# A change to a kernel

A Trainium2 kernel in Tile for eight cores. Each change is traced through the code before it is run; then its result is given, and at the end why.

## The inputs

From the reference program:

~~~python
D_MODEL = 1024
BATCH = 1
SEQ = 1024
DEPTH = 1
N_MIXERS = 2
CHUNK = 64
NORM_EPS = 1e-6
ML_HEADS = 4
ML_QK_DIM = D_MODEL // (2 * ML_HEADS)
ML_V_DIM = D_MODEL // ML_HEADS
ML_QK_WIDTH = ML_HEADS * ML_QK_DIM
ML_V_WIDTH = ML_HEADS * ML_V_DIM
ML_PROJ = 2 * ML_QK_WIDTH + 2 * ML_V_WIDTH + 2 * ML_HEADS
ML_GATE_CAP = 15.0
GDN_K_HEADS = 8
GDN_V_HEADS = 16
GDN_HEAD_DIM = 128
GDN_KEY_WIDTH = GDN_K_HEADS * GDN_HEAD_DIM
GDN_VAL_WIDTH = GDN_V_HEADS * GDN_HEAD_DIM
GDN_CONV_DIM = 2 * GDN_KEY_WIDTH + GDN_VAL_WIDTH
GDN_CONV_WIDTH = 4
GDN_PROJ = GDN_CONV_DIM + GDN_VAL_WIDTH + 2 * GDN_V_HEADS
D_FF = ((8 * D_MODEL + 3 * 256 - 1) // (3 * 256)) * 256
N_ML_LAYERS = (DEPTH + N_MIXERS - 1) // N_MIXERS
N_GDN_LAYERS = DEPTH // N_MIXERS
kernel_name = 'hybrid_mlstm_gdn_adaln_block'
_drawn_inputs = setup_float32
def setup_float32(seed: int = 0) -> dict:
    key = jax.random.key(0)
    ks = jax.random.split(key, 20)
    f32 = jnp.float32
    def nrm(k, shape, scale):
        return jax.random.normal(k, shape, f32) * scale
    x = nrm(ks[0], (BATCH, SEQ, D_MODEL), 1.0)
    c = nrm(ks[1], (BATCH, D_MODEL), 1.0)
    ada_w = nrm(ks[2], (DEPTH, D_MODEL, 6 * D_MODEL), 0.5 * D_MODEL ** -0.5)
    ada_b = nrm(ks[3], (DEPTH, 6 * D_MODEL), 0.02)
    ml_w_in = nrm(ks[4], (N_ML_LAYERS, D_MODEL, ML_PROJ), D_MODEL ** -0.5)
    i_bias = nrm(ks[5], (N_ML_LAYERS, ML_HEADS), 0.1)
    f_bias = jnp.linspace(3.0, 6.0, ML_HEADS, dtype=f32)[None, :] + nrm(ks[6], (N_ML_LAYERS, ML_HEADS), 0.1)
    ml_b_if = jnp.concatenate([i_bias, f_bias], axis=-1)
    ml_norm_w = 1.0 + nrm(ks[7], (N_ML_LAYERS, ML_V_WIDTH), 0.02)
    ml_w_out = nrm(ks[8], (N_ML_LAYERS, ML_V_WIDTH, D_MODEL), ML_V_WIDTH ** -0.5)
    gdn_w_in = nrm(ks[9], (N_GDN_LAYERS, D_MODEL, GDN_PROJ), D_MODEL ** -0.5)
    gdn_conv_w = nrm(ks[10], (N_GDN_LAYERS, GDN_CONV_WIDTH, GDN_CONV_DIM), GDN_CONV_WIDTH ** -0.5)
    gdn_a_log = jnp.log(jax.random.uniform(ks[11], (N_GDN_LAYERS, GDN_V_HEADS), f32, 1.0, 16.0))
    dt = jnp.exp(jax.random.uniform(ks[12], (N_GDN_LAYERS, GDN_V_HEADS), f32,
                                    math.log(1e-3), math.log(1e-1)))
    gdn_dt_bias = dt + jnp.log(-jnp.expm1(-dt))
    gdn_norm_w = 1.0 + nrm(ks[13], (N_GDN_LAYERS, GDN_HEAD_DIM), 0.02)
    gdn_w_out = nrm(ks[14], (N_GDN_LAYERS, GDN_VAL_WIDTH, D_MODEL), GDN_VAL_WIDTH ** -0.5)
    ffn_w_gate_up = nrm(ks[15], (DEPTH, D_MODEL, 2 * D_FF), D_MODEL ** -0.5)
    ffn_w_down = nrm(ks[16], (DEPTH, D_FF, D_MODEL), D_FF ** -0.5)
    final_norm_w = 1.0 + nrm(ks[17], (D_MODEL,), 0.02)
    return {'x': x, 'c': c, 'ada_w': ada_w, 'ada_b': ada_b,
            'ml_w_in': ml_w_in, 'ml_b_if': ml_b_if, 'ml_norm_w': ml_norm_w, 'ml_w_out': ml_w_out,
            'gdn_w_in': gdn_w_in, 'gdn_conv_w': gdn_conv_w, 'gdn_a_log': gdn_a_log,
            'gdn_dt_bias': gdn_dt_bias, 'gdn_norm_w': gdn_norm_w, 'gdn_w_out': gdn_w_out,
            'ffn_w_gate_up': ffn_w_gate_up, 'ffn_w_down': ffn_w_down, 'final_norm_w': final_norm_w}
def setup_float32(seed=0):
    import zlib
    import numpy as np
    out = dict(_drawn_inputs(seed))
    spreads = {}
    factors = {}
    for name, (base, spread) in spreads.items():
        noise = np.random.default_rng([zlib.crc32(name.encode()), seed]).standard_normal(out[name].shape)
        drawn = base * np.exp(spread * noise) if base else spread * noise
        out[name] = jnp.asarray(drawn.astype(out[name].dtype))
    for name, factor in factors.items():
        out[name] = (out[name] * factor).astype(out[name].dtype)
    return out
def setup_inputs():
    return {k: jnp.asarray(v).astype(jnp.bfloat16) for k, v in setup_float32(0).items()}
~~~

## The kernel

This version passes the check below. Lines that stand in the diff are not repeated here, as marked.

~~~python
import concourse.bass as bass
import concourse.tile as tile
from concourse import mybir
from concourse.libnrt import PhysicalAddress, get_dma_mask_from_physical, logical_to_physical_core_id
from concourse.masks import make_identity, make_upper_triangular
from concourse.kernels.custom_comms.mesh import tile_mesh_allgather_device, tile_mesh_alltoall_device
from concourse.kernels.custom_comms.operand import DstId, remote_transfer
AF = mybir.ActivationFunctionType
OP = mybir.AluOpType
F32 = mybir.dt.float32
BF = mybir.dt.bfloat16
AX = mybir.AxisListType
ALL = ("core_a", "core_b", "hbm")
GROUPS = [list(range(8))]
P = 128
KT = 8
EPS = 1e-6
FF = 2816
FH = FF // 2
NJ = FH // P
EARLY = ("ada", "wq", "wk", "wv", "M", "cmg", "qT", "kT", "Ed", "v_sb", "so", "zeros", "xn", "wg")
def input_shard_spec():
    return {
        "ada_w": (None, ALL, None),
        "c": (None, ALL),
    }
def route(arm, rank):
    lg = arm.logical % 128
    src = arm.pa.phys
    dst = logical_to_physical_core_id(lg - lg % 8 + rank, arm.node_id_4 & 1, trn_type="TRN2")
    pa = PhysicalAddress.from_phys(dst)
    mask = get_dma_mask_from_physical(src, dst)
    return DstId(rid=pa.rid, pnc=pa.pnc), mask
def after(tc, ins, other, sync=True):
# ... lines 35 to 43 stand in the diff
            after(self.tc, load, one, sync=False)
        if self.load is not None:
            after(self.tc, load, self.load, sync=False)
        self.load, self.since = load, []
# ... lines 48 to 58 stand in the diff
    def __call__(self, out, in_, hold=None):
        ins = self.tc.nc.sync.dma_start(out, in_)
        if self.last is not None:
            after(self.tc, ins, self.last, sync=False)
        if hold is not None:
            after(self.tc, ins, hold)
        self.last = ins
        return ins
def kernel(tc, ins, outs):
    nc = tc.nc
# ... lines 69 to 80 stand in the diff
            return (pool or (early if name in EARLY or name.startswith("pt") or name.startswith("hT") else const)).tile(
                shape, dt, name=name)
        ada = T_([P, 6144], BF, "ada")
        ccol = T_([P, 1], BF, "ccol")
        load(ada[:, 0:2048], ins["ada_w"][0][:, 0:2048])
        nc.scalar.dma_start(ccol[:], ins["c"].rearrange("o p -> p o"))
        pid = nc.sync.partition_id()
        hd = pid // 2
        fh = (pid % 2) * FH
        xown = T_([P, 1024], BF, "xown")
        load(xown[:], x[bass.ds(pid * 128, 128), :])
        wg = T_([P, KT, 8], BF, "wg")
        nc.scalar.dma_start(wg[:], w_in[:, :, 3072:3080])
        adab = T_([56, P], BF, "adab")
        load(adab[0:48, :], ins["ada_b"][0].rearrange("(c p) -> c p", p=P))
# ... lines 96 to 106 stand in the diff
            else:
# ... lines 108 to 172 stand in the diff
                                   scale=sc1[:, k:k + 1])
# ... lines 174 to 180 stand in the diff
            incs = [cc.remote_dma_broadcast_einops(hT[c][:].rearrange("p r k t -> p r (k t)"),
                                                   hc[c][:].rearrange("p k t -> p (k t)"),
                                                   remote_sem=cc.sems[c], repeat="R p f -> S p R f")
# ... lines 184 to 234 stand in the diff
        wgu = T_([P, KT, 2, FH], BF, "wgu")
        wd = T_([P, NJ, 1024], BF, "wd")
        load(wv[:, :, 0:128], w_in[:, :, bass.ds(pid * 128 + 1024, 128)], gcol_done)
        load(wv[:, :, 128:256], w_in[:, :, bass.ds(pid * 128 + 2048, 128)])
        load(ada[:, 2048:4096], ins["ada_w"][0][:, 2048:4096])
        load(ada[:, 4096:6144], ins["ada_w"][0][:, 4096:6144])
        wosrc = ins["ml_w_out"][0].rearrange("(k p) n -> p k n", p=P)
        gsrc = ins["ffn_w_gate_up"][0].rearrange("(k p) (g n) -> p k g n", p=P, g=2)
        dsrc = ins["ffn_w_down"][0]
        for q in range(4):
            load(wout[:, 2 * q:2 * q + 2, :], wosrc[:, 2 * q:2 * q + 2, :])
        load(fnw[:], ins["final_norm_w"][:].partition_broadcast(P))
        bulk = []
        for j0, w in ((0, 6 * P), (6 * P, 5 * P)):
            for k in range(KT):
                bulk.append((wgu[:, k, :, j0:j0 + w], gsrc[:, k, :, bass.ds(fh + j0, w)]))
        for j in range(NJ):
            bulk.append((wd[:, j, :], dsrc[bass.ds(fh + j * P, P), :]))
        def load_bulk(n, hold=None):
# ... lines 254 to 292 stand in the diff
        M = T_([P, 1024], F32, "M")
        cmg = T_([P, 8, P], F32, "cmg")
        nc.gpsimd.tensor_tensor(cmg[:, 0:4, :], cmask[:].unsqueeze(1).to_broadcast([P, 4, P]),
# ... lines 296 to 307 stand in the diff
        def scores(hf, js):
            for j in js:
# ... lines 310 to 441 stand in the diff
            with tc.collective(replica_groups=GROUPS, shared_outs=[d for d, _ in moves], sems=len(moves),
                               alternate_barrier_sems=True) as cc:
                for arm in tc.SwitchCoreId([mybir.EngineType.Pool], n=128):
                    to, mask = route(arm, arm.logical % 8 ^ 1)
                    assert mask == 0xFFFF
                    for q, (dst, src) in enumerate(moves):
                        cc.remote_dma_fused([remote_transfer(dst_ids=[to], dma_engine_mask=mask,
                                                             remote_sem=cc.sems[q].sem, src=src, dst=dst)])
                for q, (dst, _) in enumerate(moves):
                    cc.wait_inc(cc.sems[q], 16, acquire=[dst])
        to_partner([(h2T[c][:, 1, :, :], h2T[c][:, 0, :, :]) for c in range(2)])
        actT = T_([P, NJ, 256], BF, "actT", late)
        pgs = {}
        def gate_up(j, part):
# ... lines 456 to 467 stand in the diff
                    pgs[j] = psa.tile([P, 2, 256], F32, name="pg", tag="a")
                gate_up(j, part)
        for j in range(3):
            prod = product(j)
        load_bulk(NJ, prod)
        gate_row(grow[1], ms2[:, 24:32], "g2")
        for j in range(3, NJ):
            pgs[j] = psa.tile([P, 2, 256], F32, name="pg", tag="a")
            gate_up(j, slice(0, 2))
            product(j)
        act.table("natural_log_exp_and_others")
# ... lines 479 to 511 stand in the diff
        finish(1)
# ... lines 513 to 522 stand in the diff
        with tc.collective(replica_groups=GROUPS, shared_outs=[og[:]], sems=14, alternate_barrier_sems=True) as cc:
            for arm in tc.SwitchCoreId([mybir.EngineType.Pool], n=256):
                rank = arm.logical % 8
                if rank:
                    to, mask = route(arm, 0)
                    assert bin(mask).count("1") == (16 if rank < 4 else 8)
                    for h in range(2):
                        cc.remote_dma_fused([remote_transfer(dst_ids=[to], dma_engine_mask=mask,
                                                             remote_sem=cc.sems[7 * h + rank - 1].sem,
                                                             src=of[:, h, :], dst=og[:, rank - 1, h, :])])
                else:
                    cc.wait_entry_barrier(synchronizes=[og[:]])
                    for q in range(14):
                        r, h = q % 7, q // 7
                        cc.wait_inc(cc.sems[q], 16 if r < 3 else 8, acquire=[og[:, r, h, :]])
# ... lines 538 to 542 stand in the diff
~~~

## The check

Each version is built for the chip and then run in the instruction-level simulator with its race detector on. The run must end, and the outputs must be finite and agree with the reference within bounds. A version can fail by a data race, a semaphore race, a deadlock, NaN or inf, wrong values, a read of memory that it has not written, or a refusal by the build. The simulator fills memory that was never written with NaN and refuses most reads of bytes that still belong to an earlier tile. Tile gives a tile its slot at its first write; tiles of one tag take their slots in the order in which the code first writes them, while other ready work may be reordered; a deadlock over slots is found when the kernel is built.

## Change 1, to the kernel above

~~~diff
--- before.py
+++ after.py
@@ -35,9 +35,21 @@
     cls = mybir.DependencyClass.Sync if sync else mybir.DependencyClass.NoSync
     tc.add_manual_dep(ins.ins, other.ins.name, mybir.DependencyInfo(cls, mybir.DependencyReason.DATA),
                       reason="order")
-class Scalar:
+class Ordered:
+    def __init__(self, tc, eng):
+        self.tc, self.eng, self.ordered, self.last = tc, eng, False, None
+    def _run(self, ins):
+        if self.ordered and self.last is not None:
+            after(self.tc, ins, self.last, sync=False)
+        self.last = ins
+        return ins
+    def __getattr__(self, name):
+        fn = getattr(self.eng, name)
+        return lambda *a, **k: self._run(fn(*a, **k))
+class Scalar(Ordered):
     def __init__(self, tc):
-        self.tc, self.eng, self.load, self.since = tc, tc.nc.scalar, None, []
+        super().__init__(tc, tc.nc.scalar)
+        self.load, self.since = None, []
     def table(self, name):
         load = self.eng.preload_act_table_set(name)
         for one in self.since:
@@ -48,11 +60,7 @@
     def _run(self, ins):
         after(self.tc, ins, self.load, sync=False)
         self.since.append(ins)
-        return ins
-    def activation(self, *a, **k):
-        return self._run(self.eng.activation(*a, **k))
-    def copy(self, *a, **k):
-        return self._run(self.eng.copy(*a, **k))
+        return super()._run(ins)
 class Loads:
     def __init__(self, tc):
         self.tc, self.last = tc, None
@@ -69,12 +77,15 @@
     out = outs[0]
     x = ins["x"][0]
     act = Scalar(tc)
+    ve = Ordered(tc, nc.vector)
+    pe = Ordered(tc, nc.tensor)
     load = Loads(tc)
     w_in = ins["ml_w_in"][0].rearrange("(k p) n -> p k n", p=P)
     with tc.tile_pool(name="const", bufs=1) as const, \
          tc.tile_pool(name="work", bufs=2) as work, \
          tc.psum_pool(name="psa", bufs=4) as psa, \
-         tc.psum_pool(name="psw", bufs=2) as psw:
+         tc.tile_pool(name="ework", bufs=4) as ework, \
+         tc.psum_pool(name="psw", bufs=4) as psw:
         early_cm = tc.tile_pool(name="early", bufs=1)
         early = early_cm.__enter__()
         def T_(shape, dt, name, pool=None):
@@ -96,11 +107,14 @@
         load(adab[48:56, :], ins["ml_norm_w"][0].rearrange("(c p) -> c p", p=P))
         bif = T_([P, 8], BF, "bif")
         load(bif[:], ins["ml_b_if"][:].partition_broadcast(P))
+        wq = T_([P, KT, P], BF, "wq")
+        wk = T_([P, KT, P], BF, "wk")
+        load(wq[:], w_in[:, :, bass.ds(hd * 128, 128)])
         idb = T_([P, P], BF, "idb")
         make_identity(nc, idb[:])
         act.table("natural_log_exp_and_others")
         epsc = T_([P, 1], F32, "epsc")
-        nc.vector.memset(epsc[:], EPS)
+        ve.memset(epsc[:], EPS)
         def rsqrt(o, i, bias=None):
             if bias is None:
                 act.activation(o, i, AF.Ln)
@@ -108,65 +122,62 @@
                 act.activation(o, i, AF.Ln, bias=bias)
             act.activation(o, o, AF.Exp, scale=-0.5)
         cc_ = T_([P, 1], F32, "cc_")
-        nc.vector.tensor_scalar(cc_[:], ccol[:], -1.0, 80.0, OP.mult, OP.min)
+        ve.tensor_scalar(cc_[:], ccol[:], -1.0, 80.0, OP.mult, OP.min)
         ce = T_([P, 1], F32, "ce")
         act.activation(ce[:], cc_[:], AF.Exp)
-        nc.vector.tensor_scalar(ce[:], ce[:], 1.0, None, OP.add)
-        nc.vector.reciprocal(ce[:], ce[:])
+        ve.tensor_scalar(ce[:], ce[:], 1.0, None, OP.add)
+        ve.reciprocal(ce[:], ce[:])
         cact = T_([P, 1], BF, "cact")
-        nc.vector.tensor_tensor(cact[:], ccol[:], ce[:], OP.mult)
+        ve.tensor_tensor(cact[:], ccol[:], ce[:], OP.mult)
         def mod_part(lo, hi):
             n = hi - lo
             mps = psa.tile([P, n], F32, name=f"mps{lo}", tag="a")
             for q in range(n):
-                nc.tensor.matmul(mps[:, q:q + 1], ada[:, (lo + q) * P:(lo + q + 1) * P], cact[:],
+                pe.matmul(mps[:, q:q + 1], ada[:, (lo + q) * P:(lo + q + 1) * P], cact[:],
                                  start=True, stop=True)
             mp = T_([P, n], F32, f"mp{lo}")
-            mp_done = nc.vector.tensor_copy(mp[:], mps[:])
+            mp_done = ve.tensor_copy(mp[:], mps[:])
             mod_part.last = mp_done
             mall = T_([P, 8, n], F32, f"mall{lo}")
             tile_mesh_allgather_device(tc, mall[:], mp[:], "R p f -> S p R f", replica_groups=GROUPS)
             return mall
         def mod_sum(mall, lo, hi):
             ms = T_([P, hi - lo], F32, f"ms{lo}")
-            nc.vector.tensor_reduce(ms[:], mall[:].rearrange("p r f -> p f r"), AX.X, OP.add)
-            nc.vector.tensor_tensor(ms[:], ms[:], bcol[:, lo:hi], OP.add)
+            ve.tensor_reduce(ms[:], mall[:].rearrange("p r f -> p f r"), AX.X, OP.add)
+            ve.tensor_tensor(ms[:], ms[:], bcol[:, lo:hi], OP.add)
             return ms
         mall1 = mod_part(0, 16)
-        wq = T_([P, KT, P], BF, "wq")
-        wk = T_([P, KT, P], BF, "wk")
-        load(wq[:], w_in[:, :, bass.ds(hd * 128, 128)], mod_part.last)
-        load(wk[:], w_in[:, :, bass.ds(hd * 128 + 512, 128)])
+        load(wk[:], w_in[:, :, bass.ds(hd * 128 + 512, 128)], mod_part.last)
         bps = psa.tile([P, 56], BF, name="bps", tag="a")
-        nc.tensor.transpose(bps[:], adab[:], idb[:56, :56])
+        pe.transpose(bps[:], adab[:], idb[:56, :56])
         bcol = T_([P, 56], F32, "bcol")
-        nc.vector.tensor_copy(bcol[:], bps[:])
+        ve.tensor_copy(bcol[:], bps[:])
         sq = work.tile([P, 1024], BF, name="sq")
         r1 = T_([P, 1], F32, "r1")
         act.activation(sq[:], xown[:], AF.Square, scale=1.0 / 32.0, accum_out=r1[:])
         rsqrt(r1[:], r1[:], epsc[:])
         xn = T_([P, 1024], BF, "xn")
-        nc.vector.tensor_scalar(xn[:], xown[:], r1[:], None, OP.mult)
+        ve.tensor_scalar(xn[:], xown[:], r1[:], None, OP.mult)
         tps = [psa.tile([P, 4, P], BF, name=f"tp{c}", tag="a") for c in range(2)]
         for q in range(KT):
             k = (0, 2, 1, 3)[q // 2] * 2 + q % 2
-            nc.tensor.transpose(tps[k // 2 % 2][:, k // 4 * 2 + k % 2, :], xn[:, k * P:(k + 1) * P], idb[:])
+            pe.transpose(tps[k // 2 % 2][:, k // 4 * 2 + k % 2, :], xn[:, k * P:(k + 1) * P], idb[:])
         def warm(n, src):
             junk = psa.tile([P, 256], F32, name="junk", tag="a")
             for _ in range(n):
-                nc.tensor.matmul(junk[:, 0:src.free_size()], idb[:], src, start=True, stop=True)
+                pe.matmul(junk[:, 0:src.free_size()], idb[:], src, start=True, stop=True)
         warm(14, xn[:, 0:256])
         ms1 = mod_sum(mall1, 0, 16)
         sh1 = ms1[:, 0:8]
         sc1 = T_([P, 8], F32, "sc1")
-        nc.vector.tensor_scalar(sc1[:], ms1[:, 8:16], 1.0, None, OP.add)
+        ve.tensor_scalar(sc1[:], ms1[:, 8:16], 1.0, None, OP.add)
         hc = [T_([P, 2, P], BF, f"hc{c}") for c in range(4)]
         hT = [T_([P, 8, 2, P], BF, f"hT{c}") for c in range(4)]
         for c in range(4):
             for k2 in range(2):
                 k = 2 * c + k2
                 if c % 2 == 0:
-                    nc.vector.tensor_scalar(hc[c][:, k2, :], tps[0][:, c + k2, :], sc1[:, k:k + 1], sh1[:, k:k + 1],
+                    ve.tensor_scalar(hc[c][:, k2, :], tps[0][:, c + k2, :], sc1[:, k:k + 1], sh1[:, k:k + 1],
                                             OP.mult, OP.add)
                 else:
                     act.activation(hc[c][:, k2, :], tps[1][:, c - 1 + k2, :], AF.Identity, bias=sh1[:, k:k + 1],
@@ -174,7 +185,7 @@
         triu = T_([P, P], F32, "triu")
         make_upper_triangular(nc, triu[:])
         onesf = T_([P, P], F32, "onesf")
-        nc.vector.memset(onesf[:], 1.0)
+        ve.memset(onesf[:], 1.0)
         mg = T_([P, 8, 3], F32, "mg")
         ga = T_([P, 8, 3], F32, "ga")
         with tc.collective(replica_groups=GROUPS, shared_outs=[t[:] for t in hT] + [ga[:]], sems=5) as cc:
@@ -184,51 +195,50 @@
                     for c in range(4)]
             for c in range(4):
                 cc.wait_inc(cc.sems[c], incs[c], acquire=[hT[c][:]])
-            qp = psw.tile([P, 1024], F32, name="qp", tag="w")
-            kp = psw.tile([P, 1024], F32, name="kp", tag="w")
+            qp = [psw.tile([P, 512], F32, name="qp", tag="w") for _ in range(2)]
+            kp = [psw.tile([P, 512], F32, name="kp", tag="w") for _ in range(2)]
             def project(ks):
                 for k in ks:
                     for w, ps in ((wq, qp), (wk, kp)):
                         for hf in range(2):
-                            mm = nc.tensor.matmul(ps[:, hf * 512:(hf + 1) * 512], w[:, k, :],
+                            mm = pe.matmul(ps[hf][:], w[:, k, :],
                                                   hT[k // 2][:, 4 * hf:4 * hf + 4, k % 2, :],
                                                   start=(k == 0), stop=(k == KT - 1))
                 return mm
             gp = psa.tile([P, 8], F32, name="gp", tag="a")
             for k in range(KT):
-                nc.tensor.matmul(gp[:], hc[k // 2][:, k % 2, :], wg[:, k, :], start=(k == 0), stop=(k == KT - 1))
+                pe.matmul(gp[:], hc[k // 2][:, k % 2, :], wg[:, k, :], start=(k == 0), stop=(k == KT - 1))
             z = T_([P, 8], F32, "z")
-            nc.vector.tensor_tensor(z[:], gp[:], bif[:], OP.add)
-            nc.vector.tensor_scalar(z[:], z[:], 2.0 / 15.0, 80.0, OP.mult, OP.min)
+            ve.tensor_tensor(z[:], gp[:], bif[:], OP.add)
+            ve.tensor_scalar(z[:], z[:], 2.0 / 15.0, 80.0, OP.mult, OP.min)
             act.activation(z[:], z[:], AF.Exp)
-            nc.vector.tensor_scalar(z[:], z[:], 1.0, None, OP.add)
-            nc.vector.reciprocal(z[:], z[:])
-            nc.vector.tensor_scalar(z[:], z[:], -30.0, 15.0, OP.mult, OP.add)
+            ve.tensor_scalar(z[:], z[:], 1.0, None, OP.add)
+            ve.reciprocal(z[:], z[:])
+            ve.tensor_scalar(z[:], z[:], -30.0, 15.0, OP.mult, OP.add)
             L = T_([P, 4], F32, "L")
             act.activation(L[:], z[:, 4:8], AF.Exp, scale=-1.0)
             act.activation(L[:], L[:], AF.Ln, bias=1.0)
-            qk_first = project((0, 1))
+            pe.ordered = True
+            project((0, 1))
             lp = psa.tile([P, 2, 4], F32, name="lp", tag="a")
-            mm = nc.tensor.matmul(lp[:, 0, :], triu[:], L[:], start=True, stop=True)
-            after(tc, mm, qk_first, sync=False)
-            nc.tensor.matmul(lp[:, 1, :], onesf[:], L[:], start=True, stop=True)
+            pe.matmul(lp[:, 0, :], triu[:], L[:], start=True, stop=True)
+            pe.matmul(lp[:, 1, :], onesf[:], L[:], start=True, stop=True)
             mgv = mg[:].rearrange("p (h i) c -> p h i c", i=2)
             for i in range(2):
-                nc.vector.tensor_copy(mgv[:, :, i, 1], lp[:, 0, :])
-                nc.vector.tensor_copy(mgv[:, :, i, 2], lp[:, 1, :])
-                mg_done = nc.vector.tensor_tensor(mgv[:, :, i, 0], z[:, 0:4], mgv[:, :, i, 1], OP.add)
+                ve.tensor_copy(mgv[:, :, i, 1], lp[:, 0, :])
+                ve.tensor_copy(mgv[:, :, i, 2], lp[:, 1, :])
+                mg_done = ve.tensor_tensor(mgv[:, :, i, 0], z[:, 0:4], mgv[:, :, i, 1], OP.add)
             ig = cc.remote_dma_broadcast_einops(ga[:], mg[:], remote_sem=cc.sems[4], rearrange="R p S t -> S p R t")
             cc.wait_inc(cc.sems[4], ig, acquire=[ga[:]])
-            project(range(2, KT))
         zeros = T_([P, 512], F32, "zeros")
         nc.gpsimd.memset(zeros[:], 0.0)
         off = T_([P, 9], F32, "off")
-        nc.vector.memset(off[:, 0:1], 0.0)
-        nc.vector.tensor_tensor_scan(off[:, 1:9], zeros[:, 0:8], ga[:, :, 2], 0.0, OP.add, OP.add)
+        ve.memset(off[:, 0:1], 0.0)
+        ve.tensor_tensor_scan(off[:, 1:9], zeros[:, 0:8], ga[:, :, 2], 0.0, OP.add, OP.add)
         gcol = T_([P, 8], F32, "gcol")
-        gcol_done = nc.vector.tensor_tensor(gcol[:], ga[:, :, 0], off[:, 0:8], OP.add)
+        gcol_done = ve.tensor_tensor(gcol[:], ga[:, :, 0], off[:, 0:8], OP.add)
         em = T_([P, 8], F32, "em")
-        nc.vector.tensor_tensor(em[:], ga[:, :, 1], off[:, 0:8], OP.add)
+        ve.tensor_tensor(em[:], ga[:, :, 1], off[:, 0:8], OP.add)
         wv = T_([P, KT, 256], BF, "wv")
         wout = T_([P, KT, 1024], BF, "wout")
         fnw = T_([P, 1024], BF, "fnw")
@@ -254,39 +264,31 @@
             for q in range(n):
                 load(*bulk.pop(0), hold if q == 0 else None)
         load_bulk(6)
-        qT = T_([P, 1024], BF, "qT")
-        kT = T_([P, 1024], BF, "kT")
-        for hf in range(2):
-            sl = slice(hf * 512, (hf + 1) * 512)
-            act.activation(qT[:, sl], qp[:, sl], AF.Copy, scale=128.0 ** -0.5)
-            after(tc, nc.vector.tensor_copy(kT[:, sl], kp[:, sl]), gcol_done, sync=False)
         v_sb = T_([P, 8, 129], BF, "v_sb")
         nc.gpsimd.memset(v_sb[:, :, 128:129], 1.0)
         so = T_([P, 8, P], BF, "so")
-        s_last = [None]
         def vo(b2):
             ps = psa.tile([P, 2, 256], F32, name="vps", tag="a")
             for i in range(2):
                 b = 2 * b2 + i
                 for k in range(KT):
-                    mm = nc.tensor.matmul(ps[:, i, :], hT[k // 2][:, b, k % 2, :], wv[:, k, :],
-                                          start=(k == 0), stop=(k == KT - 1))
-                    if b == 0 and k == 0:
-                        after(tc, mm, s_last[0], sync=False)
-            nc.vector.tensor_copy(v_sb[:, 2 * b2:2 * b2 + 2, 0:128], ps[:, :, 0:128])
+                    pe.matmul(ps[:, i, :], hT[k // 2][:, b, k % 2, :], wv[:, k, :],
+                              start=(k == 0), stop=(k == KT - 1))
+            ve.tensor_copy(v_sb[:, 2 * b2:2 * b2 + 2, 0:128], ps[:, :, 0:128])
             act.activation(so[:, 2 * b2:2 * b2 + 2, :], ps[:, :, 128:256], AF.Tanh, scale=0.5)
-        act.table("exp_and_others")
         cmask = T_([P, P], F32, "cmask")
         nc.gpsimd.memset(cmask[:], 0.0)
         nc.gpsimd.affine_select(out=cmask[:], in_=cmask[:], compare_op=OP.is_ge, fill=1e30,
                                 base=0, pattern=[[1, P]], channel_multiplier=-1)
         idf = T_([P, P], F32, "idf")
         make_identity(nc, idf[:])
+        project(range(2, 6))
+        ve.ordered = act.ordered = True
         grs = []
         for hf in range(2):
             gr = psa.tile([P, 512], F32, name="gr", tag="a")
             for b in range(4):
-                gr_last = nc.tensor.matmul(gr[:, b * P:(b + 1) * P],
+                pe.matmul(gr[:, b * P:(b + 1) * P],
                                            gcol[:, 4 * hf + b:4 * hf + b + 1].to_broadcast([P, P]), idf[:],
                                            start=True, stop=True)
             grs.append(gr)
@@ -296,12 +298,25 @@
                                 gcol[:, 0:4].unsqueeze(2).to_broadcast([P, 4, P]), OP.subtract)
         nc.gpsimd.tensor_tensor(cmg[:, 4:8, :], cmask[:].unsqueeze(1).to_broadcast([P, 4, P]),
                                 gcol[:, 4:8].unsqueeze(2).to_broadcast([P, 4, P]), OP.subtract)
-        nc.vector.tensor_tensor_scan(M[:, 0:512], zeros[:], grs[0][:], 0.0, OP.max, OP.max)
-        nc.vector.tensor_tensor_scan(M[:, 512:1024], zeros[:], grs[1][:], M[:, 511:512], OP.max, OP.max)
+        project(range(6, 8))
+        mi = T_([P, 8, P], F32, "mi")
         for hf in range(2):
             hs = slice(4 * hf, 4 * hf + 4)
-            nc.vector.tensor_tensor(cmg[:, hs, :], cmg[:, hs, :],
-                                    M[:, hf * 512:(hf + 1) * 512].rearrange("p (a b) -> p a b", a=4), OP.add)
+            Mh = M[:, hf * 512:(hf + 1) * 512]
+            ve.tensor_tensor_scan(Mh, zeros[:], grs[hf][:], M[:, 511:512] if hf else 0.0, OP.max, OP.max)
+            Mh = Mh.rearrange("p (a b) -> p a b", a=4)
+            ve.tensor_tensor(cmg[:, hs, :], cmg[:, hs, :], Mh, OP.add)
+            nc.gpsimd.tensor_tensor(mi[:, hs, :], Mh, idf[:].unsqueeze(1).to_broadcast([P, 4, P]), OP.mult)
+        act.table("exp_and_others")
+        qT = T_([P, 1024], BF, "qT")
+        kT = T_([P, 1024], BF, "kT")
+        for hf in range(2):
+            sl = slice(hf * 512, (hf + 1) * 512)
+            act.activation(qT[:, sl], qp[hf][:], AF.Copy, scale=128.0 ** -0.5)
+            if hf:
+                act.copy(kT[:, sl], kp[hf][:])
+            else:
+                ve.tensor_copy(kT[:, sl], kp[hf][:])
         y = T_([P, 8, 130], BF, "y")
         yss = y[:].rearrange("p a b -> p (a b)").bitcast(F32).rearrange("p (a b) -> p a b", a=8)
         pts = {}
@@ -310,132 +325,137 @@
                 t0 = max(j * P, hf * 512)
                 w = (hf + 1) * 512 - t0
                 sps = psa.tile([P, 512], F32, name="sps", tag="a")
-                s_last[0] = nc.tensor.matmul(sps[:, 0:w], kT[:, j * P:(j + 1) * P], qT[:, t0:t0 + w], start=True, stop=True)
+                pe.matmul(sps[:, 0:w], kT[:, j * P:(j + 1) * P], qT[:, t0:t0 + w], start=True, stop=True)
                 pt = T_([P, 512], BF, f"pt{hf}_{j}")
                 pts[hf, j] = (pt, t0)
                 dd = 0
                 if j >= 4 * hf:
-                    nc.vector.tensor_tensor(pt[:, 0:P], sps[:, 0:P], Ed[:, j, :], OP.mult)
+                    ve.tensor_tensor(pt[:, 0:P], sps[:, 0:P], Ed[:, j, :], OP.mult)
                     dd = P
                 if w > dd:
-                    E = work.tile([P, 512], BF, name="E")
+                    E = ework.tile([P, 512], BF, name="E")
                     act.activation(E[:, dd:w], M[:, t0 + dd:t0 + w], AF.Exp, bias=gcol[:, j:j + 1], scale=-1.0)
-                    nc.vector.tensor_tensor(pt[:, dd:w], sps[:, dd:w], E[:, dd:w], OP.mult)
+                    ve.tensor_tensor(pt[:, dd:w], sps[:, dd:w], E[:, dd:w], OP.mult)
         Ed = T_([P, 8, P], BF, "Ed")
-        def values(hf):
-            nd = psw.tile([P, 4, 256], F32, name="nd", tag="w")
-            hs = slice(hf * 4, hf * 4 + 4)
-            for ti in range(4):
-                tt = hf * 4 + ti
+        def values(tts):
+            hf, n = tts[0] // 4, len(tts)
+            nd = psw.tile([P, n, 256], F32, name="nd", tag="w")
+            hs = slice(tts[0], tts[0] + n)
+            for ti, tt in enumerate(tts):
                 for j in range(tt + 1):
                     pt, t0 = pts[hf, j]
                     o = tt * P - t0
-                    nc.tensor.matmul(nd[:, ti, 0:129], pt[:, o:o + P], v_sb[:, j, :], start=(j == 0), stop=(j == tt))
+                    pe.matmul(nd[:, ti, 0:129], pt[:, o:o + P], v_sb[:, j, :], start=(j == 0), stop=(j == tt))
+            den = nd[:, :, 128]
+            dd = work.tile([P, 2], F32, name="dd")[:, 0:n]
+            ve.scalar_tensor_tensor(dd, den, -1.0, em[:, hs], OP.mult, OP.max)
+            ve.tensor_tensor(dd, dd, den, OP.max)
+            ve.scalar_tensor_tensor(y[:, hs, 0:128], so[:, hs, :], 1.0, nd[:, :, 0:128], OP.add, OP.mult)
+            for ti, tt in enumerate(tts):
                 sqh = work.tile([P, P], BF, name="sqh")
-                act.activation(sqh[:], nd[:, ti, 0:128], AF.Square, scale=1.0 / 16.0,
-                                     accum_out=yss[:, tt, 64:65])
-            den = nd[:, :, 128]
-            dd = work.tile([P, 4], F32, name="dd")
-            nc.vector.scalar_tensor_tensor(dd[:], den, -1.0, em[:, hs], OP.mult, OP.max)
-            nc.vector.tensor_tensor(dd[:], dd[:], den, OP.max)
-            d2 = work.tile([P, 4], F32, name="d2")
-            nc.vector.scalar_tensor_tensor(d2[:], dd[:], 0.5 * EPS, dd[:], OP.mult, OP.mult)
-            nc.vector.scalar_tensor_tensor(y[:, hs, 0:128], so[:, hs, :], 1.0, nd[:, :, 0:128], OP.add, OP.mult)
-            nc.vector.tensor_tensor(yss[:, hs, 64], yss[:, hs, 64], d2[:], OP.add)
+                act.activation(sqh[:], nd[:, ti, 0:128], AF.Square, scale=1.0 / 16.0, accum_out=yss[:, tt, 64:65])
+            ve.scalar_tensor_tensor(dd, dd, 0.5 * EPS, dd, OP.mult, OP.mult)
+            return lambda: ve.tensor_tensor(yss[:, hs, 64], yss[:, hs, 64], dd, OP.add)
         act.activation(Ed[:, 0:4, :], cmg[:, 0:4, :], AF.Exp, scale=-1.0)
+        vo(0)
         scores(0, range(4))
-        vo(0)
+        vo(1)
         act.activation(Ed[:, 4:8, :], cmg[:, 4:8, :], AF.Exp, scale=-1.0)
         scores(1, range(0, 2))
-        vo(1)
+        mcol = T_([P, 8], F32, "mcol")
+        ve.tensor_reduce(mcol[:], mi[:], AX.X, OP.add)
+        ve.tensor_tensor(em[:], em[:], mcol[:], OP.subtract)
+        act.activation(em[:], em[:], AF.Exp)
+        ends = [values((0, 1))]
+        vo(2)
         mall2 = mod_part(16, 48)
         scores(1, range(2, 4))
-        vo(2)
+        ends.append(values((2, 3)))
         scores(1, range(4, 6))
         vo(3)
         scores(1, range(6, 8))
-        mcp = psa.tile([P, 8], F32, name="mcp", tag="a")
-        for b in range(8):
-            nc.tensor.matmul(mcp[:, b:b + 1], M[0:1, b * P:(b + 1) * P], onesf[0:1, 0:1], start=True, stop=True)
-        nc.vector.tensor_tensor(em[:], em[:], mcp[:], OP.subtract)
-        act.activation(em[:], em[:], AF.Exp)
-        values(0)
         ms2 = mod_sum(mall2, 16, 48)
         sh2 = ms2[:, 8:16]
         sc2 = T_([P, 8], F32, "sc2")
-        nc.vector.tensor_scalar(sc2[:], ms2[:, 16:24], 1.0, None, OP.add)
+        ve.tensor_scalar(sc2[:], ms2[:, 16:24], 1.0, None, OP.add)
         grow = [T_([P, 1024], BF, "g1row"), T_([P, 1024], BF, "g2row")]
         def gate_row(t, col, nm):
             gb = T_([P, 8], BF, nm + "b")
-            nc.vector.tensor_copy(gb[:], col)
+            ve.tensor_copy(gb[:], col)
             for hf in range(2):
                 ps = psa.tile([P, 512], F32, name="gps", tag="a")
                 for k in range(4):
-                    nc.tensor.matmul(ps[:, k * P:(k + 1) * P], gb[:, 4 * hf + k:4 * hf + k + 1].to_broadcast([P, P]),
-                                     idb[:], start=True, stop=True)
+                    pe.matmul(ps[:, k * P:(k + 1) * P], gb[:, 4 * hf + k:4 * hf + k + 1].to_broadcast([P, P]),
+                              idb[:], start=True, stop=True)
                 act.copy(t[:, hf * 512:(hf + 1) * 512], ps[:])
         gate_row(grow[0], ms2[:, 0:8], "g1")
-        values(1)
+        ends.append(values((4, 5)))
+        ends.append(values((6,)))
+        ends.append(values((7,)))
+        for end in ends:
+            end()
+        warm(30, pts[1, 0][0][:, 0:256])
         early_cm.__exit__(None, None, None)
         late_cm = tc.tile_pool(name="late", bufs=1)
         late = late_cm.__enter__()
         yr = T_([P, 8, 130], BF, "yr")
+        ve.ordered = act.ordered = pe.ordered = False
         yrf = yr[:].rearrange("p a b -> p (a b)").bitcast(F32)
         tile_mesh_alltoall_device(tc, yrf.rearrange("p (a b) -> p a b", a=8), yss, "R p S t -> S p R t",
                                   replica_groups=GROUPS)
         act.table("natural_log_exp_and_others")
-        warm(16, y[:, 6:8, 0:128])
         rs = T_([P, 4], F32, "rs")
         ssv = yrf.rearrange("p (h i b) -> p h i b", h=4, i=2)
-        rs_add = nc.vector.tensor_tensor(rs[:], ssv[:, :, 0, 64], ssv[:, :, 1, 64], OP.add)
+        rs_add = ve.tensor_tensor(rs[:], ssv[:, :, 0, 64], ssv[:, :, 1, 64], OP.add)
         load_bulk(10, rs_add)
         rsqrt(rs[:], rs[:])
         yn = T_([P, 8, P], BF, "yn")
         for h in range(4):
             hs = slice(2 * h, 2 * h + 2)
-            if h % 2:
+            if h == 3:
                 act.activation(yn[:, hs, :], yr[:, hs, 0:128], AF.Copy, scale=rs[:, h:h + 1])
             else:
-                nc.vector.tensor_scalar(yn[:, hs, :], yr[:, hs, 0:128], rs[:, h:h + 1], None, OP.mult)
-        ytp = psa.tile([P, 8, P], BF, name="ytp", tag="a")
+                ve.tensor_scalar(yn[:, hs, :], yr[:, hs, 0:128], rs[:, h:h + 1], None, OP.mult)
+        nwh = T_([P, 8], F32, "nwh")
+        ve.tensor_scalar(nwh[:], bcol[:, 48:56], 0.5, None, OP.mult)
+        ytp = [psa.tile([P, n, P], BF, name="ytp", tag="a") for n in (5, 3)]
+        ynT = [T_([P, n, P], BF, f"ynT{n}") for n in (5, 3)]
         for k in range(KT):
-            nc.tensor.transpose(ytp[:, k, :], yn[:, k, :], idb[:])
-        nwh = T_([P, 8], F32, "nwh")
-        nc.vector.tensor_scalar(nwh[:], bcol[:, 48:56], 0.5, None, OP.mult)
-        ynT = T_([P, 8, P], BF, "ynT")
-        nc.vector.tensor_tensor(ynT[:, 0:4, :], ytp[:, 0:4, :], nwh[:, 0:4].unsqueeze(2).to_broadcast([P, 4, P]), OP.mult)
-        nc.vector.tensor_tensor(ynT[:, 4:8, :], ytp[:, 4:8, :], nwh[:, 4:8].unsqueeze(2).to_broadcast([P, 4, P]), OP.mult)
-        ops = psw.tile([P, 1024], F32, name="ops", tag="w")
+            pe.transpose(ytp[k // 5][:, k % 5, :], yn[:, k, :], idb[:])
+        ve.tensor_tensor(ynT[0][:], ytp[0][:], nwh[:, 0:5].unsqueeze(2).to_broadcast([P, 5, P]), OP.mult)
+        for k in range(5, KT):
+            act.activation(ynT[1][:, k - 5, :], ytp[1][:, k - 5, :], AF.Copy, scale=nwh[:, k:k + 1])
         x1 = T_([P, 1024], F32, "x1")
         s2 = T_([P, 4], F32, "s2")
         for nq in range(4):
             sl = slice(nq * 256, (nq + 1) * 256)
+            ops = psw.tile([P, 256], F32, name="ops", tag="w")
             for k in range(KT):
-                last_out = nc.tensor.matmul(ops[:, sl], ynT[:, k, :], wout[:, k, sl], start=(k == 0), stop=(k == KT - 1))
-            nc.vector.tensor_tensor(x1[:, sl], ops[:, sl], grow[0][:, sl], OP.mult)
-            nc.vector.tensor_tensor(x1[:, sl], x1[:, sl], xown[:, sl], OP.add)
+                pe.matmul(ops[:], ynT[k // 5][:, k % 5, :], wout[:, k, sl], start=(k == 0), stop=(k == KT - 1))
+            ve.tensor_tensor(x1[:, sl], ops[:], grow[0][:, sl], OP.mult)
+            ve.tensor_tensor(x1[:, sl], x1[:, sl], xown[:, sl], OP.add)
             sq = work.tile([P, 256], BF, name="sq2")
             act.activation(sq[:], x1[:, sl], AF.Square, scale=1.0 / 32.0, accum_out=s2[:, nq:nq + 1])
         xb = T_([P, 256], BF, "xb")
-        nc.vector.tensor_copy(xb[:], x1[:, 512:768])
+        ve.tensor_copy(xb[:], x1[:, 512:768])
         warm(10, xb[:])
         r2 = T_([P, 1], F32, "r2")
-        nc.vector.tensor_reduce(r2[:], s2[:], AX.X, OP.add)
+        ve.tensor_reduce(r2[:], s2[:], AX.X, OP.add)
         rsqrt(r2[:], r2[:], epsc[:])
         act.table("silu_and_others")
         h2 = T_([P, 1024], BF, "h2")
         for nh in range(2):
             sl = slice(nh * 512, (nh + 1) * 512)
-            nc.vector.tensor_scalar(h2[:, sl], x1[:, sl], r2[:], None, OP.mult)
+            ve.tensor_scalar(h2[:, sl], x1[:, sl], r2[:], None, OP.mult)
         h2T = [T_([P, 2, 4, P], BF, f"h2T{c}") for c in range(2)]
         tps = [psa.tile([P, 4, P], BF, name=f"tq{c}", tag="a") for c in range(2)]
         for q in range(KT):
             k = q // 2 + q % 2 * 4
-            nc.tensor.transpose(tps[k // 4][:, k % 4, :], h2[:, k * P:(k + 1) * P], idb[:])
+            pe.transpose(tps[k // 4][:, k % 4, :], h2[:, k * P:(k + 1) * P], idb[:])
         for k in range(KT):
             o = h2T[k // 4][:, 0, k % 4, :]
             if k < 4:
-                ev = nc.vector.tensor_scalar(o, tps[0][:, k, :], sc2[:, k:k + 1], sh2[:, k:k + 1], OP.mult, OP.add)
+                ev = ve.tensor_scalar(o, tps[0][:, k, :], sc2[:, k:k + 1], sh2[:, k:k + 1], OP.mult, OP.add)
             else:
                 act.activation(o, tps[1][:, k - 4, :], AF.Identity, bias=sh2[:, k:k + 1], scale=sc2[:, k:k + 1])
         def to_partner(moves):
@@ -456,12 +476,12 @@
             cs = slice(part.start * P, part.stop * P)
             for g in range(2):
                 for k in range(KT):
-                    nc.tensor.matmul(pgs[j][:, g, cs], wgu[:, k, g, j * P:(j + 1) * P], h2T[k // 4][:, part, k % 4, :],
+                    pe.matmul(pgs[j][:, g, cs], wgu[:, k, g, j * P:(j + 1) * P], h2T[k // 4][:, part, k % 4, :],
                                      start=(k == 0), stop=(k == KT - 1))
         def product(j):
             sg_ = work.tile([P, 256], F32, name="sg_")
             act.activation(sg_[:], pgs[j][:, 0, :], AF.Silu)
-            return nc.vector.tensor_tensor(actT[:, j, :], sg_[:], pgs[j][:, 1, :], OP.mult)
+            return ve.tensor_tensor(actT[:, j, :], sg_[:], pgs[j][:, 1, :], OP.mult)
         for part in (slice(0, 1), slice(1, 2)):
             for j in range(3):
                 if part.start == 0:
@@ -479,33 +499,33 @@
         part = T_([P, 2, 512], BF, "part", late)
         rpart = T_([P, 2, 512], BF, "rpart", late)
         for j in range(NJ):
-            nc.vector.tensor_tensor(wd[:, j, :], wd[:, j, :], grow[1][:], OP.mult)
+            ve.tensor_tensor(wd[:, j, :], wd[:, j, :], grow[1][:], OP.mult)
         def down(dp, tok, sl, stop):
             for j in range(NJ):
-                nc.tensor.matmul(dp, actT[:, j, tok * P:(tok + 1) * P], wd[:, j, sl], start=(j == 0),
+                pe.matmul(dp, actT[:, j, tok * P:(tok + 1) * P], wd[:, j, sl], start=(j == 0),
                                  stop=stop and j == NJ - 1)
         halves = [slice(0, 512), slice(512, 1024)]
         pd = [psa.tile([P, 512], F32, name="pd", tag="a") for _ in halves]
         for nh, sl in enumerate(halves):
             down(pd[nh][:], 1, sl, True)
             if nh == 0:
-                nc.vector.tensor_copy(part[:, 0, :], pd[nh][:])
+                ve.tensor_copy(part[:, 0, :], pd[nh][:])
             else:
                 act.copy(part[:, 1, :], pd[nh][:])
         to_partner([(rpart[:, nh, :], part[:, nh, :]) for nh in range(2)])
         xr = T_([P, 2, 512], BF, "xr", late)
         for nh in range(2):
-            nc.vector.tensor_tensor(xr[:, nh, :], x1[:, halves[nh]], rpart[:, nh, :], OP.add)
+            ve.tensor_tensor(xr[:, nh, :], x1[:, halves[nh]], rpart[:, nh, :], OP.add)
         s3 = T_([P, 3], F32, "s3")
         zf = T_([P, 1024], F32, "zf", late)
         chunks = ((0, 512), (512, 768), (768, 1024))
         dqs = [psa.tile([P, hi - lo], F32, name="dq", tag="a") for lo, hi in chunks]
         def finish(q):
             lo, hi = chunks[q]
-            nc.tensor.matmul(dqs[q][:], idb[:], xr[:].rearrange("p h n -> p (h n)")[:, lo:hi], start=False, stop=True)
+            pe.matmul(dqs[q][:], idb[:], xr[:].rearrange("p h n -> p (h n)")[:, lo:hi], start=False, stop=True)
             sq = work.tile([P, 512], BF, name="sq3")
             act.activation(sq[:, 0:hi - lo], dqs[q][:], AF.Square, scale=1.0 / 32.0, accum_out=s3[:, q:q + 1])
-            nc.vector.tensor_tensor(zf[:, lo:hi], dqs[q][:], fnw[:, lo:hi], OP.mult)
+            ve.tensor_tensor(zf[:, lo:hi], dqs[q][:], fnw[:, lo:hi], OP.mult)
         down(dqs[0][:], 0, slice(*chunks[0]), False)
         down(dqs[1][:], 0, slice(*chunks[1]), False)
         finish(0)
@@ -513,10 +533,10 @@
         down(dqs[2][:], 0, slice(*chunks[2]), False)
         finish(2)
         r3 = T_([P, 1], F32, "r3")
-        nc.vector.tensor_reduce(r3[:], s3[:], AX.X, OP.add)
+        ve.tensor_reduce(r3[:], s3[:], AX.X, OP.add)
         rsqrt(r3[:], r3[:], epsc[:])
         of = T_([P, 2, 512], BF, "of", late)
-        nc.vector.tensor_scalar(of[:, 0, :], zf[:, 0:512], r3[:], None, OP.mult)
+        ve.tensor_scalar(of[:, 0, :], zf[:, 0:512], r3[:], None, OP.mult)
         act.activation(of[:, 1, :], zf[:, 512:1024], AF.Copy, scale=r3[:])
         og = T_([P, 7, 2, 512], BF, "og", late)
         nc.gpsimd.memset(og[:], 0.0)
@@ -538,5 +558,5 @@
         for h in range(2):
             for r in range(8):
                 src = og[:, r - 1, h, :] if r else of[:, h, :]
-                nc.sync.dma_start(out[0, r * P:(r + 1) * P, h * 512:(h + 1) * 512], src)
+                (nc.sync if r % 2 == 0 else nc.scalar).dma_start(out[0, r * P:(r + 1) * P, h * 512:(h + 1) * 512], src)
         late_cm.__exit__(None, None, None)
~~~

### Trace

1. The hunks, in order.
   - `Ordered` wraps an engine. While `ordered` is set, each instruction gets a NoSync edge from `last`. `Scalar` becomes a subclass.
   - `ve` and `pe` are added, with pool `ework` (bufs=4). `psw` goes from 2 to 4 buffers.
   - The wq load moves earlier, and wk takes the hold.
   - qp and kp become two one-bank tiles each, tag "w". `pe.ordered = True` is set before `project((0, 1))`, and the other projections move later.
   - `ve.ordered = act.ordered = True` is set before the gr tiles. `mi` is new, and the qT/kT evacuations move after the scans.
   - E moves to `ework`. `values` takes a list, `dd` becomes [P,2], and the last addition becomes a returned lambda.
   - `mcol` replaces `mcp`. There are five `values` calls, then `for end in ends: end()`, a longer `warm`, then ordering off.
   - ytp and ynT split 5/3, and ops is allocated per quarter. The rest renames, and the output DMAs use two queues.

2. Wrapper. `act.activation` is not defined on the class, so `__getattr__` returns the lambda calling `Scalar._run`. That adds the table edge and then runs `super()._run`. `self.eng` is set in `__init__`, so `table` finds `self.eng.preload_act_table_set`. `ins` is returned, so `mod_part.last`, `gcol_done` and `rs_add` still hold instructions.

3. PSUM banks. `psa` has 4 slots. Its largest tiles are 512 F32 = 2048 B, and ytp is now 5*128*2 = 1280 B. `psw` has 4 slots: qp and kp are 2048 B, nd is at most 2*256*4 = 2048 B, and ops is 1024 B. That makes 4 + 4 = 8 banks.
   Accumulation in nd: the group for ti=0 stops before ti=1 starts in the same bank. The second `start` clears bits only, and the Trainium skill's PSUM page says the data stay. The first group is finished by then, so nothing is lost.

4. qp and kp. `project((0, 1))` first writes them as qp[0], qp[1], kp[0], kp[1], filling four "w" slots. Each accumulates k=0..7 across three calls with `start=(k == 0)`, one bank per tile. The reads (`act.activation(qT...`, `act.copy(kT...`, `ve.tensor_copy(kT...`) come before any nd write in the code, so the slots can be freed.

5. `pe` order against "a" slots. Does any PE write wait for a reader that comes later in the code? The two gr tiles are read by the two scans before any sps or vps. Each vps is read inside its own `vo`, and sps inside its own trip of `scores`. The mps tile is copied at once, and the gps tiles are copied by `act.copy` in the same trip. Every such reader precedes the PE write that needs the slot, so tag "a" closes.

6. em. Formerly M's row was turned to a column by matmuls. Now `mi` is M times the identity per block, and `ve.tensor_reduce(mcol[:], mi[:], AX.X, OP.add)` leaves M[p, 128b+p]. M comes from gr, which is broadcast over partitions, so rows agree and the column is the same. The GpSimd multiply reads only SBUF tiles (M, idf). em is subtracted and exponentiated before `values((0, 1))`.

7. E in `ework`. Each E is written by `act` and read by the next `ve` product in the same trip. The fifth E needs the first one's reader, which is earlier in the code. Closed.

8. dd. Is its lifetime still inside one call? `dd = work.tile([P, 2], F32, name="dd")[:, 0:n]` comes from `work`, which has `bufs=2`. It is one name at one site, so all five calls share one tag and two slots. In each call `ve.scalar_tensor_tensor(dd, den, -1.0, em[:, hs], OP.mult, OP.max)` is the first write. The final read is `ve.tensor_tensor(yss[:, hs, 64], yss[:, hs, 64], dd, OP.add)`, which sits in the lambda and is issued only by `for end in ends: end()`.
   - Call 1, tts (0,1): dd#0 takes slot 0. Its last reader is end0.
   - Call 2, tts (2,3): dd#1 takes slot 1. Its last reader is end1.
   - Call 3, tts (4,5): dd#2's first write needs a slot. Slot 0 is freed only after every access of dd#0, end0 included; slot 1 only after end1.
   - Calls 4 and 5 need two more.

9. Could end0 be moved ahead of dd#2's write, since other ready work may be reordered? Its data needs are only yss columns for blocks 0 and 1, and dd#0, all available. What forbids it is the order edge. `ve.ordered` was set True before the gr loop and goes False only after `late` is entered, past the ends loop. Each `ve` instruction therefore has an edge from the one before it. The chain runs dd#2's write, the rest of call 3, calls 4 and 5, then end0. So end0 must come after dd#2's write, and dd#2's write must come after end0. A NoSync edge is still a scheduling edge: it constrains the order in which the instruction may be placed.

10. Does anything break the cycle? In the old code dd was consumed inside `values` by the d2 line, and there were two calls for two slots. Now there are five live tiles for two slots. `[:, 0:n]` slices the same tile and makes no new tag. The `dd = 0` in `scores` is a separate local integer. sqh, also two slots, is written by `act` and read by nobody afterwards, so it does not join the cycle. The cycle is fixed by the code, independent of timing.

11. Remaining places. `warm(30, pts[1, 0][0][:, 0:256])` reads a pt of j=0, hf=1 with t0=512, w=512, dd=0, so all 512 columns are written, and the early pool exits after it. For ynT, `k // 5` and `k % 5` give tile 0 for k=0..4 and tile 1 for 5..7, with sizes 5 and 3; the ACT scale `nwh[:, k:k + 1]` matches its k. ops has four quarters in four "w" slots, each read in its own trip. The output DMAs on the ACT queue only read og; the deciding waits stand in the acquiring lines above them.

12. Weighing. No data or value fault was found elsewhere. The dd cycle is certain on every schedule and would be met while the kernel is built, when the scheduler cannot place dd#2's first write. The forecast is a deadlock over the `work` slots of dd.

Verdict before the run: it deadlocks (chance of passing: 4 in 100).

### Result

The version deadlocked.

~~~text
concourse.bass_interp.DeadlockException: Deadlock detected!
Tile dd_649 (needed by I-650, InstTensorScalarPtr from kernel.py::48) is waiting for a slot of tag 'dd' (without tag= or offset=, a tile's tag is its name) of pool 'work' (bufs=2); all of that tag's slots are held by dd_473, dd_563.
If the tiles on a line above must be live at the same time, raise bufs= for their tag or give some of them another tag.
Core 0, ins I-651, InstTensorTensor from kernel.py::48 deadlocked waiting for instruction I-650, InstTensorScalarPtr from kernel.py::48 to complete in instruction I-651
Core 0, ins I-652, InstTensorScalarPtr from kernel.py::48 deadlocked waiting for instruction I-651, InstTensorTensor from kernel.py::48 to start in instruction I-652
Core 0, ins I-667, InstTensorScalarPtr from kernel.py::4
~~~

## Trying a fix

Steps 8 and 9 found it: dd_649 is call 3's tile, first written by I-650, while dd_473 and dd_563 await end0 and end1. A repair can supply five live slots; distinct names in `const` give exactly five and keep the late additions.

~~~diff
--- before.py
+++ after.py
@@ -348,5 +348,5 @@
                     pe.matmul(nd[:, ti, 0:129], pt[:, o:o + P], v_sb[:, j, :], start=(j == 0), stop=(j == tt))
             den = nd[:, :, 128]
-            dd = work.tile([P, 2], F32, name="dd")[:, 0:n]
+            dd = T_([P, n], F32, f"dd{tts[0]}")[:]
             ve.scalar_tensor_tensor(dd, den, -1.0, em[:, hs], OP.mult, OP.max)
             ve.tensor_tensor(dd, dd, den, OP.max)
~~~

The names dd0, dd2, dd4, dd6 and dd7 each get a slot of their own, so no first write waits for an `end`. All other tiles of a shared tag have their readers before the write that reuses the slot. The new tiles hold at most 8 bytes of data per partition each, before padding. The remaining risk is a full SBUF (the printed tiles already come near 208 KB of about 213 KB) or a fault that the build stop hid; both look less likely than a pass. Chance of passing: 88 in 100.

The patched version passed the check.

The pass confirms that five separately named `dd` tiles remove the slot wait and that they fit in SBUF beside the other tiles; the patched version was not run on a chip. The patch cures the fault: the tiles live together have slots of their own, and the deferred additions and the order edges stay. It adds no order and gives up only a little `const` space. Another place to mend is the `work` pool, with a tag for each call.

## Why change 1 failed

The rule that decides the case is that a slot is kept until its tile's last access; it comes from the message and from how Tile releases tiles. Before the change, `values` ran only twice and read its `dd` for the last time in its own `d2` line, so two slots were enough and no tile waited for code after the call.

On a chip. The build stops while the instructions are being ordered, so no program exists and nothing reaches a chip.

The trace in hindsight. The forecast was right, and the build bore out steps 8 and 9, the steps that decided it. Step 1 is inexact where it says "The rest renames": `vo(0)` also moves ahead of `scores(0, range(4))`, `if h % 2:` becomes `if h == 3:`, and several `after` edges are dropped, none of which bears on the fault. The failing build stopped early, so it did not fully test steps 3 to 7 and 11; the patched version keeps the lines they discuss, and they held in its check. No second fault showed.

To carry over. When a change defers a tile's last read past a run of calls that each write a new tile of that tag, count the tiles live at once against `bufs`, and check whether order edges or data dependences keep the deferred reads behind the first write of a tile that needs one of their slots.
